# A change to a kernel

A Trainium2 kernel in Tile. Each change is traced through the code before it is run; then its result is given, and at the end why.

## The inputs

From the reference program:

~~~python
D_MODEL = 1024
BATCH = 1
SEQ = 256
DEPTH = 2
MEM_LEN = 256
HEAD_DIM = 64
EPS = 1e-6
A_WIDTH = D_MODEL // 2
A_HEADS = A_WIDTH // HEAD_DIM
MOBA_BLOCK = 256
MOBA_TOPK = 3
MOBA_QCHUNK = 64
B_HEADS = 4
B_VW = D_MODEL // 4
B_DV = B_VW // B_HEADS
B_DK = B_DV // 2
B_KW = B_HEADS * B_DK
GATE_RANK = 16
GATE_TEMP = 16.0
GLA_CHUNK = 64
M_WIDTH = D_MODEL // 4
M_HEADS = 4
M_DH = M_WIDTH // M_HEADS
IN_SPLITS = (A_WIDTH, A_WIDTH, A_WIDTH, A_WIDTH,
             B_KW, B_KW, B_VW, B_VW, GATE_RANK,
             M_WIDTH, M_WIDTH)
IN_PROJ = sum(IN_SPLITS)
N_META = 16
N_MIXERS = 2
POOL_WINDOWS = (2, 4, 8, 16)
N_POOL_GROUPS = len(POOL_WINDOWS)
POOL_GROUP = D_MODEL // N_POOL_GROUPS
DIFF_HEAD_DIM = 64
DIFF_HEADS = D_MODEL // (2 * DIFF_HEAD_DIM)
D_FF = 256 * ((8 * D_MODEL // 3 + 255) // 256)
Q_BLOCK = 128
N_POOL_LAYERS = (DEPTH + 1) // 2
N_ATTN_LAYERS = DEPTH // 2
_drawn_inputs = setup_inputs
def setup_inputs(seed=0):
    out = dict(first_inputs(seed))
    for name, value in second_inputs(seed + 1).items():
        if name != "x":
            out[name + "_2"] = value
    return out
def setup_inputs(seed=0):
    import zlib
    import numpy as np
    out = dict(_drawn_inputs(seed))
    spreads = {}
    factors = {'g_pre': 3.799,
     'g_q_moba': 8.0,
     'g_k_moba': 8.0,
     'b_gate_up': 4.244,
     'g_gla_out': 8.0,
     'g_mem': 8.0,
     'g_q_mem': 8.0,
     'g_k_mem': 8.0,
     'ffn_norm_post_2': 25.008,
     'attn_lambda_q1_2': 141.64,
     'attn_lambda_k1_2': 134.192,
     'attn_lambda_q2_2': 43.041,
     'attn_subln_2': 200.0,
     'ffn_norm_pre_2': 7.192,
     'mix_norm_pre_2': 8.0,
     'mix_norm_post_2': 8.0,
     'pool_b_2': 8.0,
     'pool_scale_2': 5.846}
    for name, (base, spread) in spreads.items():
        noise = np.random.default_rng([zlib.crc32(name.encode()), seed]).standard_normal(out[name].shape)
        drawn = base * np.exp(spread * noise) if base else spread * noise
        out[name] = __import__('jax').numpy.asarray(drawn.astype(out[name].dtype))
    for name, factor in factors.items():
        out[name] = (out[name] * factor).astype(out[name].dtype)
    return out
~~~

## The kernel

This version passes the check below. Parts that the changes do not touch are left out, as marked.

~~~python
import math
from contextlib import ExitStack, contextmanager, nullcontext
import numpy as np
import concourse.bass as bass
import concourse.tile as tile
from concourse import mybir
F32 = mybir.dt.float32
F32R = mybir.dt.float32r
U32 = mybir.dt.uint32
AF = mybir.ActivationFunctionType
OP = mybir.AluOpType
AX = mybir.AxisListType
PSUM = bass.MemoryType.PSUM
D = 1024
S = 256
KD = 8
NMETA = 16
L2 = NMETA + S
FF = 2816
KF = FF // 128
# ... lines 21 to 26 stand in the diff
C_QA, C_KA, C_VA, C_GA, C_QB, C_KB, C_VB, C_GB, C_RB, C_QM, C_GM = (
    0, 512, 1024, 1536, 2048, 2176, 2304, 2560, 2816, 2832, 3088)
def block(name, idx, k, c, w=128):
# ... lines 30 to 39 stand in the diff
    for c in cols:
        for k in range(nk):
            p += block(name, idx, k, c)
    return p
def plan_kouter(name, idx, cols, ks):
    p = []
    for k in ks:
        for c in cols:
            p += block(name, idx, k, c)
    return p
# ... lines 50 to 56 stand in the diff
GP_BD = ()
GATES = (((4, 5), (0, 1), (2, 3), (6, 7)), ((4, 5), (6, 7), (0, 1), (2, 3)))
# ... lines 59 to 77 stand in the diff
        p += plan_cols("w_in", (l,), [(C_GA + 128 * m, C_GB + 128 * (m - 4), C_GM + 128 * (m - 6))[(m > 3) + (m > 5)]
                                      for m in (a, b)], KD)
    if l == 0:
        p += plan_mem(1)
    for g in WOUT_GROUPS:
        p += plan_kouter("w_out", (l,), [128 * m for m in g], WOUT_ORDER[l])
    return p
NG = 3
def plan_ffn(i, j):
    p = []
    for k in range(KD):
        for m in range(NG):
            p += block("ffn_w1_2", (i, j), k, 128 * m)
            p += block("ffn_w3_2", (i, j), k, 128 * m)
    for m in range(NG, KF):
        p += plan_cols("ffn_w1_2", (i, j), (128 * m,), KD)
        p += plan_cols("ffn_w3_2", (i, j), (128 * m,), KD)
    p += plan_cols("ffn_w2_2", (i, j), [128 * m for m in range(KD)], KF)
    return p
def plan_pool():
    p = []
    for g in range(4):
        for k in range(2):
            p += block("pool_w_2", (0, g), k, 0, 256)
    return p
def plan_attn():
    p = plan_kouter("attn_w_qkv_2", (0,), [2048 + 128 * m for m in range(6)], range(KD))
    p += plan_cols("attn_w_qkv_2", (0,), [2048 + 128 * m for m in (6, 7)], KD)
    for m in range(8):
        p += plan_cols("attn_w_qkv_2", (0,), (128 * m, 1024 + 128 * m), KD)
# ... lines 108 to 110 left out
def full_plan():
    p, bounds = plan_first(0) + plan_first(1), []
    for q in (plan_ffn(0, 0), plan_pool(), plan_ffn(0, 1), plan_ffn(1, 0), plan_attn(), plan_ffn(1, 1)):
        p += q
        bounds.append(len(p))
    return p, bounds
def vec_names():
    v = []
    for l in range(2):
        v += [("g_pre", (l,), 8), ("g_mem", (l,), 8), ("ffn_norm_pre_2", (l, 0), 8), ("ffn_norm_pre_2", (l, 1), 8),
              ("ffn_norm_post_2", (l, 0), 8), ("ffn_norm_post_2", (l, 1), 8), ("mix_norm_pre_2", (l,), 8),
              ("mix_norm_post_2", (l,), 8), ("g_q_moba", (l,), 1), ("g_k_moba", (l,), 1), ("g_q_mem", (l,), 1),
              ("g_k_mem", (l,), 1), ("b_gate_up", (l,), 1), ("g_gla_out", (l,), 1)]
    v += [("pool_b_2", (0,), 8), ("pool_scale_2", (0,), 8), ("attn_subln_2", (0,), 1)]
    v += [(f"attn_lambda_{n}_2", (0,), 1) for n in ("q1", "k1", "q2", "k2")]
    return v
VEC = {}
NVEC = 0
for _n, _i, _w in vec_names():
    VEC[_n, _i] = NVEC
    NVEC += _w
class Kern:
    def __init__(self, tc, ctx, io):
        self.tc, self.nc, self.io, self.ctx = tc, tc.nc, io, ctx
        self.uid = 0
        nc = self.nc
# ... lines 137 to 143 stand in the diff
        self.plan, self.bounds = full_plan()
        self.deferred = None
        self.pos = 0
        self.nchunk = -(-len(self.plan) // CH)
        self.chunks = {}
        self.loaded = 0
        self.table("natural_log_exp_and_others")
        self.vec = self.const.tile([128, NVEC + 512], F32, name="vec")
        nc.sync.dma_start(self.vec, io["vecs"])
        self.h = [self.res.tile([128, L2], F32, name=f"h{k}") for k in range(KD)]
        self.xh = [self.res.tile([128, L2], F32R, name=f"xh{k}") for k in range(KD)]
        self.xl = [self.res.tile([128, L2], F32R, name=f"xl{k}") for k in range(KD)]
# ... lines 156 to 162 left out
    def nm(self, s):
        self.uid += 1
        return f"{s}_{self.uid}"
    def gv(self, name, idx, k=0, w=1):
        o = VEC[name, idx] + k
        return self.vec[:, o:o + w]
    def table(self, name):
        self.tc.keep_in_program_order(self.nc.scalar.preload_act_table_set(name))
    def load_chunk(self, n, pieces=1):
        nc = self.nc
        raw = self.wraw.tile([128, CH * 128], F32, name=self.nm("raw"), tag="raw")
# ... lines 174 to 176 left out
        hi = self.whi.tile([128, CH * 128], F32R, name=self.nm("hi"), tag="hi")
        lo = self.wlo.tile([128, CH * 128], F32R, name=self.nm("lo"), tag="lo")
        st = min(w, ST)
        for a in range(0, CH * 128, st):
            s = slice(a, a + st)
# ... lines 182 to 184 left out
    def prefetch(self, n, after=()):
        while self.loaded < min(self.nchunk, n + WB):
# ... lines 187 to 191 left out
    def take(self, n, name):
        while self.plan[self.pos] is None:
            self.pos += 1
        assert self.plan[self.pos][0] == name, (self.plan[self.pos], name)
        c, o = divmod(self.pos, CH)
        assert o + n <= CH
        if o == 0 or c not in self.chunks:
            if c in self.chunks and any(0 < b - self.pos <= DEFER for b in self.bounds):
                self.deferred = c
            else:
                self.prefetch(c)
        self.pos += n
        hi, lo = self.chunks[c]
        s = slice(128 * o, 128 * (o + n))
        return hi[:, s], lo[:, s]
    def mm3(self, out, a, b, start, stop):
        mm = self.nc.tensor.matmul
        mm(out, a[1], b[0], start=start, stop=False)
        mm(out, a[0], b[1], start=False, stop=False)
        mm(out, a[0], b[0], start=False, stop=stop)
    def mm3s(self, outs, ws, x, start, stop):
        mm = self.nc.tensor.matmul
        for out, w in zip(outs, ws):
            mm(out, w[1], x[0], start=start, stop=False)
            mm(out, w[0], x[0], start=False, stop=False)
        for out, w in zip(outs, ws):
            mm(out, w[0], x[1], start=False, stop=stop)
    @contextmanager
    def psum(self, **tags):
        with self.tc.tile_pool(name=self.nm("psum"), bufs=1, space=PSUM, reuse_waits="tile") as p:
            for t, n in tags.items():
                self.banks[t] = p, n
            yield
        for t in tags:
            del self.banks[t]
    def bank(self, tag="mm"):
        p, n = self.banks[tag]
        return p.tile([128, 512], F32, name=self.nm(tag), tag=tag, bufs=n)
    def consts(self):
        nc, c = self.nc, self.const
        t = lambda n, s, dt=F32: c.tile(s, dt, name=n)
        ms = nc.gpsimd.memset
        self.eps = t("eps", [128, 1])
        ms(self.eps, EPS)
        self.eps2 = t("eps2", [128, 1])
        ms(self.eps2, EPS * EPS)
        self.one = t("one", [128, 1])
        ms(self.one, 1.0)
        self.mean = t("mean", [128, 128])
        ms(self.mean, 1.0 / D)
        self.blk = t("blk", [128, 128])
        ms(self.blk, 0.0)
        ms(self.blk[0:64, 0:64], 1.0 / 64)
        ms(self.blk[64:128, 64:128], 1.0 / 64)
        self.mean128 = t("mean128", [128, 128])
        ms(self.mean128, 1.0 / 128)
        self.ident = t("ident", [128, 128])
        ms(self.ident, 1.0)
        nc.gpsimd.affine_select(out=self.ident, in_=self.ident, pattern=[[-1, 128]], compare_op=OP.is_equal,
                                fill=0.0, base=0, channel_multiplier=1)
    def consts_first(self, c):
# ... lines 253 to 263 stand in the diff
        self.hmask = t("hmask", [128, 256])
        ms(self.hmask, 0.0)
        for h in range(4):
            ms(self.hmask[32 * h:32 * h + 32, 64 * h:64 * h + 64], 1.0)
        self.hm4 = t("hm4", [128, 4])
        ms(self.hm4, 0.0)
        for h in range(4):
            ms(self.hm4[32 * h:32 * h + 32, h:h + 1], 1.0)
        self.lmask = {}
        for T in (32, 16, 8, 4, 2, 1):
            m = t(f"lm{T}", [128, 64 // T, T])
            ms(m, 1.0)
            nc.gpsimd.affine_select(out=m, in_=m, pattern=[[-2 * T, 64 // T], [0, T]], compare_op=OP.is_ge, fill=0.0,
                                    base=0, channel_multiplier=1)
            nc.gpsimd.affine_select(out=m, in_=m, pattern=[[2 * T, 64 // T], [0, T]], compare_op=OP.is_ge, fill=0.0,
# ... lines 279 to 281 left out
        d0 = self.t1.tile([128, 512], F32, name="d0", tag="lg", bufs=4)[:, 0:256]
        nc.gpsimd.iota(d0, pattern=[[1, 256]], base=-128, channel_multiplier=-1, allow_small_or_imprecise_dtypes=True)
        nc.gpsimd.affine_select(out=d0, in_=d0, pattern=[[-1, 256]], compare_op=OP.is_ge, fill=-BIG, base=128,
                                channel_multiplier=1)
        for h in range(8):
            nc.gpsimd.tensor_scalar(self.alibi[:, h, :], d0, 2.0 ** (-(h + 1)), None, op0=OP.mult)
    def rsqrt(self, out, src, eps, n, tmp):
        self.nc.scalar.activation(tmp, src, AF.Ln, bias=eps, scale=1.0)
        self.nc.scalar.activation(out, tmp, AF.Exp, bias=0.0, scale=-0.5)
# ... lines 291 to 293 left out
    def split_scaled(self, hi, lo, x, g):
        a = self.nc.scalar.activation(hi, x, AF.Copy, scale=g)
        return a, self.nc.vector.scalar_tensor_tensor(lo, x, g, hi.bitcast(F32), op0=OP.mult, op1=OP.subtract)
    def sumsq(self, src, pool, n, tag, eng, qtag="sq"):
        nc = self.nc
        acc = pool.tile([128, n], F32, name=self.nm("acc"), tag=tag, bufs=1)
        for k, x in enumerate(src):
            if k == 0:
                nc.scalar.activation(acc, x, AF.Square)
            else:
                q = pool.tile([128, n], F32, name=self.nm("sq"), tag=qtag, bufs=2)
                nc.scalar.activation(q, x, AF.Square)
                eng.tensor_add(acc, acc, q)
        return acc
    def first_block(self):
        tc, nc = self.tc, self.nc
        with ExitStack() as ctx:
            P = lambda **k: ctx.enter_context(tc.tile_pool(**k))
            self.c1 = P(name="c1", bufs=1)
            self.p1 = P(name="p1", bufs=1)
            self.t1 = P(name="t1", bufs=2)
            self.consts_first(self.c1)
            ctx.enter_context(self.psum(mm=3, mb=3, gl=2))
# ... lines 317 to 320 left out
    def mem_prep(self, l):
        nc, p1, t1 = self.nc, self.p1, self.t1
        self.mh, self.ml = [], []
        if l == 0:
            t = p1.tile([128, KD, S], F32, name="memt", tag="ga")
            mt = [t[:, k, :] for k in range(KD)]
            nc.sync.dma_start(t, self.io["memt"].rearrange("k p n -> p k n"))
        else:
            mt = []
            for i, (p, tag) in enumerate(((p1, "att"), (t1, "X"))):
                t = p.tile([128, 4, S], F32, name=self.nm("memt"), tag=tag, bufs=1)
                mt += [t[:, k, :] for k in range(4)]
                nc.sync.dma_start(t, self.io["memt"][4 * i:4 * i + 4].rearrange("k p n -> p k n"))
        for k, m in enumerate(mt):
            hi = p1.tile([128, S], F32R, name=self.nm("mh"), tag=f"mh{k}")
            lo = p1.tile([128, S], F32R, name=self.nm("ml"), tag=f"ml{k}")
            self.split_scaled(hi, lo, m, self.gv("g_mem", (l,), k))
            self.mh.append(hi)
            self.ml.append(lo)
            if l == 0:
                if k == 0:
                    acc = t1.tile([128, S], F32, name="macc", tag="xacc", bufs=1)
                    nc.scalar.activation(acc, m, AF.Square)
                else:
                    q = t1.tile([128, S], F32, name=self.nm("mq"), tag="hsq")
                    nc.scalar.activation(q, m, AF.Square)
                    nc.gpsimd.tensor_add(acc, acc, q)
                self.macc = acc
# ... lines 349 to 363 stand in the diff
        nc.scalar.activation(sq, src, AF.Square)
        ps = self.bank("gl")
        nc.tensor.matmul(ps[:, :S], self.blk, sq, start=True, stop=True)
# ... lines 367 to 401 stand in the diff
        nc.scalar.activation(a, x, AF.Abs)
        nc.scalar.activation(a, a, AF.Exp, bias=0.0, scale=-1.0)
        nc.scalar.activation(a, a, AF.Ln, bias=self.one, scale=1.0)
        nc.vector.scalar_tensor_tensor(a, x, 0.0, a, op0=OP.min, op1=OP.subtract)
        nc.scalar.activation(a, a, AF.Exp)
        return a
    def dense(self, name, xh, xl, n, nk, o=0):
        ps = self.bank()
        for k in range(nk):
            w = self.take(1, name)
            self.mm3(ps[:, :n], w, (xh[k][:, o:o + n], xl[k][:, o:o + n]), k == 0, k == nk - 1)
# ... lines 413 to 441 stand in the diff
        h = [t[:, NMETA:] for t in self.h]
        xh = [t[:, NMETA:] for t in self.xh]
        xl = [t[:, NMETA:] for t in self.xl]
        for k in range(KD):
# ... lines 446 to 470 stand in the diff
        kb = p1.tile([128, S], F32, name=self.nm("kb"), tag="kb")
        nc.vector.scalar_tensor_tensor(qb, pqb[:, :S], 32.0 ** -0.5, r, op0=OP.mult, op1=OP.mult)
        nc.vector.tensor_mul(kb, pkb[:, :S], r)
# ... lines 474 to 500 stand in the diff
                    ps = self.dense("w_in", xh, xl, S, KD)
                    nc.vector.tensor_mul(ga[:, m, :], ps[:, :S], r)
                    if m == ms[0]:
                        yield
                sg = self.sigmoid(ga[:, ms[0]:ms[1] + 1, :].rearrange("p m n -> p (m n)"))
                for i, m in enumerate(ms):
# ... lines 507 to 566 stand in the diff
            for steps in ((0,), (1,), (0,), (0, 1), (1,)):
                for i in steps:
                    next(mem[i], None)
                fill(more)
        for _ in more:
            pass
        if l == 0:
            self.mem_prep(1)
            for _ in self.mem_kv(1):
# ... lines 576 to 584 stand in the diff
            for n, k in enumerate(WOUT_ORDER[l]):
                for p in ps:
                    self.mm3(p[:, :S], self.take(1, "w_out"), (ch[k], cl[k]), n == 0, n == KD - 1)
            for m, p in zip(g, ps):
                nc.vector.tensor_add(h[m], h[m], p[:, :S])
    def moba_pair(self, m, q, k, va, out):
        nc, p1, t1 = self.nc, self.p1, self.t1
        R = [slice(64 * e, 64 * e + 64) for e in range(2)]
        ps = [self.bank("mb") for _ in range(2)]
        for a, b, qs in ((0, 128, slice(0, 128)), (128, 384, slice(128, 256))):
            for e in range(2):
                nc.tensor.matmul(ps[e][:, a:b], q[R[e], qs], k[R[e], 0:b - a], start=True, stop=True)
        lgs, pts = [], []
        for e in range(2):
            lg = t1.tile([128, 512], F32, name=self.nm("lg"), tag="lg", bufs=4)
            st = t1.tile([128, 4], F32, name=self.nm("sm"), tag="sm", bufs=4)
            for t, (a, b, c) in enumerate(((0, 128, 128), (128, 384, 0))):
                nc.vector.tensor_tensor_reduce(lg[:, a:b], ps[e][:, a:b], self.alibi[:, 2 * m + e, c:256], -1.0, BIG,
                                               OP.add, OP.min, st[:, t:t + 1])
                nc.scalar.activation(lg[:, a:b], lg[:, a:b], AF.Exp, bias=st[:, t:t + 1], scale=-1.0,
                                     accum_out=st[:, 2 + t:3 + t])
            nc.vector.reciprocal(st[:, 2:4], st[:, 2:4])
            for t, (a, b) in enumerate(((0, 128), (128, 384))):
                nc.vector.tensor_scalar(lg[:, a:b], lg[:, a:b], st[:, 2 + t:3 + t], None, op0=OP.mult)
            lgs.append(lg)
        yield
        for lg in lgs:
            pt = self.bank("mb")
            for b in range(3):
                nc.tensor.transpose(pt[:, 128 * b:128 * b + 128], lg[:, 128 * b:128 * b + 128], self.ident)
            pT = t1.tile([128, 512], F32, name=self.nm("pT"), tag="pT", bufs=2)
            nc.scalar.copy(pT[:, :384], pt[:, :384])
            pts.append(pT)
        yield
        po = self.bank("gl")
        for j in range(2):
# ... lines 621 to 627 stand in the diff
    def mem_pair(self, m, q, k, mv, out):
        nc, p1, t1 = self.nc, self.p1, self.t1
        R = [slice(64 * e, 64 * e + 64) for e in range(2)]
        ps = [self.bank("mb") for _ in range(2)]
        for t in range(2):
            for e in range(2):
                nc.tensor.matmul(ps[e][:, 256 * t:256 * t + 256], q[R[e], 128 * t:128 * t + 128], k[R[e], :],
                                 start=True, stop=True)
        lgs, pts = [], []
        for e in range(2):
            st = t1.tile([128, 4], F32, name=self.nm("sm"), tag="sm", bufs=4)
            nc.vector.tensor_reduce(st[:, 0:2], ps[e].rearrange("p (t n) -> p t n", t=2), axis=AX.X, op=OP.max,
                                    negate=True)
            lg = t1.tile([128, 512], F32, name=self.nm("lg"), tag="lg", bufs=4)
            for t in range(2):
                s = slice(256 * t, 256 * t + 256)
                nc.scalar.activation(lg[:, s], ps[e][:, s], AF.Exp, bias=st[:, t:t + 1], scale=1.0,
                                     accum_out=st[:, 2 + t:3 + t])
            nc.vector.reciprocal(st[:, 2:4], st[:, 2:4])
            for t in range(2):
                s = slice(256 * t, 256 * t + 256)
                nc.vector.tensor_scalar(lg[:, s], lg[:, s], st[:, 2 + t:3 + t], None, op0=OP.mult)
            lgs.append(lg)
        yield
        for lg in lgs:
            pt = self.bank("mb")
            for j in range(2):
                for t in range(2):
                    nc.tensor.transpose(pt[:, 256 * j + 128 * t:256 * j + 128 * t + 128],
                                        lg[:, 256 * t + 128 * j:256 * t + 128 * j + 128], self.ident)
            pT = t1.tile([128, 512], F32, name=self.nm("pT"), tag="pT", bufs=2)
            nc.scalar.copy(pT, pt)
            pts.append(pT)
        yield
        po = self.bank("mb")
        for j in range(2):
# ... lines 664 to 670 stand in the diff
    def gla(self, l, rb, qb, kb, vb):
        nc, p1, t1 = self.nc, self.p1, self.t1
        T1 = lambda n, sh=[128, S], tag=None: t1.tile(sh, F32, name=self.nm(n), tag=tag or n, bufs=1)
        wg = self.vec[0:16, NVEC + 128 * l:NVEC + 128 * l + 128]
        pz = self.bank("gl")
        nc.tensor.matmul(pz[:, :S], wg, rb, start=True, stop=True)
        bg = self.gv("b_gate_up", (l,))
        az = T1("az")
        nc.scalar.activation(az, pz[:, :S], AF.Abs, bias=bg, scale=1.0)
        nc.scalar.activation(az, az, AF.Exp, bias=0.0, scale=-1.0)
        nc.scalar.activation(az, az, AF.Ln, bias=self.one, scale=1.0)
        la = T1("la")
        nc.vector.tensor_scalar(la, pz[:, :S], bg, 0.0, op0=OP.add, op1=OP.min)
        nc.vector.tensor_sub(la, la, az)
        b = T1("b")
        nc.vector.tensor_tensor_scan(b, self.reset, la, 0.0, OP.mult, OP.add)
        eb = T1("eb")
        nc.scalar.activation(eb, b, AF.Exp, bias=0.0, scale=1.0 / 16)
        qe = p1.tile([128, S], F32, name=self.nm("qe"), tag="qe")
        nc.vector.tensor_mul(qe, qb, eb)
        b4 = b.rearrange("p (c t) -> p c t", c=4)
        kd = T1("kd", tag="az")
        nc.vector.tensor_sub(kd.rearrange("p (c t) -> p c t", c=4), b4, b4[:, :, 63:64].to_broadcast([128, 4, 64]))
        nc.scalar.activation(kd, kd, AF.Exp, bias=0.0, scale=-1.0 / 16)
        nc.vector.tensor_mul(kd, kd, kb)
        pt = self.bank("gl")
        for t in range(2):
            nc.tensor.transpose(pt[:, 128 * t:128 * t + 128], kd[:, 128 * t:128 * t + 128], self.ident)
# ... lines 699 to 701 left out
        for c in range(3):
            rows = slice(64 * (c % 2), 64 * (c % 2) + 64)
            pu = self.bank("gl")
            nc.tensor.matmul(pu[:, :S], kT[rows, c // 2, :], vb[rows, c // 2, :], start=True, stop=True)
            s = p1.tile([128, S], F32, name=self.nm("st"), tag=f"st{c}")
            nc.vector.tensor_mul(s, pu[:, :S], self.hmask)
            if c:
                nc.vector.scalar_tensor_tensor(s, st[-1], eb[:, 64 * c + 63:64 * c + 64], s, op0=OP.mult, op1=OP.add)
            st.append(s)
        yield
        TS = (32, 16, 8, 4, 2, 1)
        X = T1("X", [128, 6, S])
        for n, T in enumerate(TS):
            bb = b.rearrange("p (c t) -> p c t", t=2 * T)
            nc.vector.tensor_sub(X[:, n, :].rearrange("p (c t) -> p c t", t=2 * T), bb,
                                 bb[:, :, T - 1:T].to_broadcast([128, S // (2 * T), 2 * T]))
        Xf = X.rearrange("p n t -> p (n t)")
        nc.scalar.activation(Xf, Xf, AF.Abs)
        nc.scalar.activation(Xf, Xf, AF.Exp, bias=0.0, scale=-1.0 / 16)
        yield
        prod = T1("prod", tag="qkr")
        nc.gpsimd.tensor_mul(prod, qb, kb)
        pd = self.bank("gl")
# ... lines 725 to 728 left out
        att = p1.tile([128, 8, 128], F32, name=self.nm("att"), tag="att")
        for g in range(8):
            nc.scalar.activation(att[:, g, :], self.ident, AF.Copy, scale=dc[:, g:g + 1])
        def prepare(n):
            T = TS[n]
            v = X[:, n, :].rearrange("p (c u t) -> p c u t", u=2, t=T)
            for u, src in ((0, kb), (1, qb)):
                (nc.gpsimd if u in GP_MUL else nc.vector).tensor_mul(
                    v[:, :, u, :], v[:, :, u, :], src.rearrange("p (c u t) -> p c u t", u=2, t=T)[:, :, u, :])
            bd = t1.tile([128, 4, S // 2], F32, name=self.nm("bd"), tag="lg", bufs=4)
            (nc.gpsimd if n in GP_BD else nc.vector).tensor_tensor(
                bd.rearrange("p h (c t) -> p h c t", t=T),
                v[:, None, :, 1, :].to_broadcast([128, 4, S // (2 * T), T]),
                self.hm4[:, :, None, None].to_broadcast([128, 4, S // (2 * T), T]), op=OP.mult)
            return bd
        def finish(n, bd):
            T = TS[n]
            ps = self.bank("gl")
            for t in range(2):
                nc.tensor.matmul(ps[:, 256 * t:256 * t + 256], X[:, n, 128 * t:128 * t + 128],
                                 bd[:, :, 64 * t:64 * t + 64], start=True, stop=True)
            nc.vector.copy_predicated(
                att.rearrange("p g (c u t) -> p g c u t", u=2, t=T)[:, :, :, 1, :],
                self.lmask[T].bitcast(U32)[:, None, :, :].to_broadcast([128, 8, 64 // T, T]),
# ... lines 753 to 780 left out
    def rsq(self, out, src, eps, tmp):
        self.nc.scalar.activation(tmp, src, AF.Ln, bias=eps, scale=1.0)
        self.nc.scalar.activation(out, tmp, AF.Exp, bias=0.0, scale=-0.5)
    def boundary(self, fg, pss, g, after, lo=0, cols=False):
        nc, t2 = self.nc, self.t2
        R = lambda t: t[:, lo:]
        W = lambda nme, b=1: t2.tile([128, L2], F32, name=self.nm(nme), tag=nme, bufs=b)
        s, tmp = W("s"), W("ms")
        self.rsq(R(s), pss[:, lo:L2], self.eps, R(tmp))
        acc = W("acc")
        for k in range(KD):
# ... lines 792 to 794 left out
            add = nc.vector.tensor_add(R(h), R(h), R(fg[k])) if k == 0 else add
# ... lines 796 to 810 left out
    def token_scale(self, acc, after, lo=0, cols=False):
# ... lines 812 to 814 left out
        tmp = t2.tile([128, L2], F32, name=self.nm("rt"), tag="ms")
        if cols:
            rc = t2.tile([128, 4], F32, name=self.nm("rc"), tag="rc")
# ... lines 818 to 829 left out
    def branch_out(self, ps, m, gpost, c, lo, st, bias=None, direct=1):
        nc, t2 = self.nc, self.t2
        W = lambda nme, b=1: t2.tile([128, L2], F32, name=self.nm(nme), tag=nme, bufs=b)
        R = lambda t: t[:, lo:]
# ... lines 834 to 838 left out
        else:
            scale, b, sg, bg = bias
# ... lines 841 to 846 left out
            nc.gpsimd.tensor_add(R(st["acc"]), R(st["acc"]), R(q))
# ... lines 848 to 855 left out
    def ffn(self, i, j, scale, lo=0):
# ... lines 857 to 859 left out
        with self.psum(mm=7), self.tc.tile_pool(name=self.nm("ffn"), bufs=1, reuse_waits="tile") as fp:
            fh = [fp.tile([128, L2], F32R, name=self.nm("fh"), tag=f"fh{m}") for m in range(KF)]
            fl = [fp.tile([128, L2], F32R, name=self.nm("fl"), tag=f"fl{m}") for m in range(KF)]
            X = [(self.xh[k][:, lo:], self.xl[k][:, lo:]) for k in range(KD)]
            def act(m, pa, pb):
                W = lambda nme: t2.tile([128, L2], F32, name=self.nm(nme), tag=nme, bufs=2)[:, lo:]
# ... lines 866 to 879 left out
            for m in range(NG, KF):
                pa = self.dense("ffn_w1_2", self.xh, self.xl, n, KD, lo)
                pb = self.dense("ffn_w3_2", self.xh, self.xl, n, KD, lo)
# ... lines 883 to 889 left out
    def pool_mixer(self, scale):
        nc, t2 = self.nc, self.t2
        rc = scale()
        st = {}
        with self.psum(mm=7), self.tc.tile_pool(name="poolp", bufs=1, reuse_waits="tile") as pp:
# ... lines 895 to 932 left out
            for m in range(KD):
# ... lines 934 to 936 left out
                nc.tensor.matmul(ps[:, 16:160], zt[:, 0, f], m1[:, g, :], start=True, stop=False,
                                 skip_group_check=True)
                nc.tensor.matmul(ps[:, 0:32], zt[0:16, 2, f], m0[:, g, :], start=False, stop=False,
                                 skip_group_check=True)
                nc.tensor.matmul(ps[:, 144:272], zt[:, 1, f], m1[:, g, 0:128], start=False, stop=True,
                                 skip_group_check=True)
# ... lines 943 to 946 left out
    def diff_attention(self, scale):
        nc, t2 = self.nc, self.t2
        st_out = {}
        with self.psum(mm=3, at=4), self.tc.tile_pool(name="dap", bufs=1, reuse_waits="tile") as dp, \
                self.tc.tile_pool(name="dat", bufs=2, reuse_waits="tile") as dt:
            cm = dp.tile([128, L2], F32, name="cm")
            nc.gpsimd.memset(cm, 0.0)
            nc.gpsimd.affine_select(out=cm[:, 144:], in_=cm[:, 144:], pattern=[[-1, 128]], compare_op=OP.is_ge,
                                    fill=-BIG, base=0, channel_multiplier=1)
# ... lines 956 to 971 left out
            X = [(self.xh[k], self.xl[k]) for k in range(KD)]
# ... lines 973 to 994 left out
            def head(m):
# ... lines 996 to 1006 left out
                for a, b, qs in ((0, 144, slice(0, 128)), (144, 416, slice(128, 256))):
                    for c in range(2):
                        rows = slice(64 * c, 64 * c + 64)
# ... lines 1010 to 1042 left out
                sq = dt.tile([128, S], F32, name=self.nm("sq"), tag="dsq")
# ... lines 1044 to 1065 left out
            heads = [head(m) for m in range(8)]
# ... lines 1067 to 1077 left out
    def second_block(self):
        nc, tc = self.nc, self.tc
        with ExitStack() as ctx:
            self.t2 = ctx.enter_context(tc.tile_pool(name="t2", bufs=1, reuse_waits="tile"))
# ... lines 1082 to 1086 left out
            acc = self.sumsq(self.h, t2, L2, "acc", nc.gpsimd)
# ... lines 1088 to 1113 left out
def pack(inputs):
    A = {n: np.asarray(v) for n, v in inputs.items()}
    plan, _ = full_plan()
# ... lines 1117 to 1155 left out
~~~

## The check

Each version is built for the chip and then run in the instruction-level simulator with its race detector on. The run must end, and the outputs must be finite and agree with the reference within bounds. A version can fail by a data race, a semaphore race, a deadlock, NaN or inf, wrong values, a read of memory that it has not written, or a refusal by the build. The simulator fills memory that was never written with NaN and refuses most reads of bytes that still belong to an earlier tile. Tile gives a tile its slot at its first write; tiles of one tag take their slots in the order in which the code first writes them, while other ready work may be reordered; a deadlock over slots is found when the kernel is built.

## Change 1, to the kernel above

~~~diff
--- before.py
+++ after.py
@@ -21,6 +21,7 @@
 EPS = 1e-6
 CH = 8
 WB = 6
+RB = 4
 ST = 1024
 BIG = 1e30
 LAMBDA_INIT = 0.8 - 0.6 * math.exp(-0.3)
@@ -30,10 +31,13 @@
     return [(name, idx, 128 * k, c + 128 * n) for n in range(w // 128)]
 def plan_in(l):
     p = []
-    for k in range(KD):
-        p += block("w_in", (l,), k, C_VB, 256)
-        p += block("w_in", (l,), k, C_QB)
-        p += block("w_in", (l,), k, C_KB)
+    for k in range(0, KD, 2):
+        for j in (k, k + 1):
+            p += block("w_in", (l,), j, C_VB, 256)
+            p += block("w_in", (l,), j, C_QM, 256)
+        for j in (k, k + 1):
+            p += block("w_in", (l,), j, C_QB)
+            p += block("w_in", (l,), j, C_KB)
     return p
 def plan_cols(name, idx, cols, nk):
     p = []
@@ -50,7 +54,7 @@
 WOUT_ORDER = ((4, 5, 0, 1, 2, 3, 6, 7), (4, 5, 6, 7, 0, 1, 2, 3))
 GLA_HEAD = 0
 BP = ()
-STATS_K = 5
+STATS_K = 4
 DEFER = 12
 AFTER_K = 3
 GP_MUL = ()
@@ -59,19 +63,15 @@
 WOUT_GROUPS = ((0, 1, 2), (3, 4, 5), (6, 7))
 WO_GROUPS = ((0, 1, 2), (3, 4, 5, 6), (7,))
 def plan_mem(l):
-    p = plan_cols("w_mem_kv", (l,), (0, 128), KD)
+    p = []
     for k in range(KD):
-        p += block("w_mem_kv", (l,), k, 256, 256)
+        p += block("w_mem_kv", (l,), k, 0, 512)
     return p
 def plan_first(l):
     p = plan_in(l)
-    qm = plan_cols("w_in", (l,), [C_QM + 128 * m for m in range(2)], KD)
-    p += qm if l else []
-    p += plan_cols("w_in", (l,), [C_KA + 128 * m for m in range(4)], KD)
-    p += plan_cols("w_in", (l,), [C_QA + 128 * m for m in range(4)], KD)
-    p += [] if l else qm
-    for k in range(KD):
-        p += block("w_in", (l,), k, C_VA, 512)
+    for c in (C_KA, C_QA, C_VA):
+        for k in range(KD):
+            p += block("w_in", (l,), k, c, 512)
     if l == 0:
         p += plan_mem(0)
     for a, b in GATES[l]:
@@ -137,7 +137,7 @@
         P = lambda **k: ctx.enter_context(tc.tile_pool(**k))
         self.const = P(name="const", bufs=1)
         self.res = P(name="res", bufs=1)
-        self.wraw = P(name="wraw", bufs=WB)
+        self.wraw = P(name="wraw", bufs=RB)
         self.whi = P(name="whi", bufs=WB)
         self.wlo = P(name="wlo", bufs=WB)
         self.banks = {}
@@ -253,11 +253,6 @@
         nc = self.nc
         t = lambda n, s, dt=F32: c.tile(s, dt, name=n)
         ms = nc.gpsimd.memset
-        self.hsel = t("hsel", [128, 4, 8])
-        ms(self.hsel, 0.0)
-        for j in range(4):
-            for e in range(2):
-                ms(self.hsel[64 * e:64 * e + 64, j, 2 * j + e:2 * j + e + 1], 1.0 / 64)
         self.reset = t("reset", [128, 256])
         ms(self.reset, 1.0)
         ms(self.reset.rearrange("p (c t) -> p c t", c=4)[:, :, 0:1], 0.0)
@@ -349,15 +344,19 @@
     def stats(self, acc, r, rc):
         nc, t1 = self.nc, self.t1
         ps = self.bank("mb")
-        nc.tensor.matmul(ps[:, :S], self.mean, acc, start=True, stop=True)
+        if r is not None:
+            nc.tensor.matmul(ps[:, :S], self.mean, acc, start=True, stop=True)
         for t in range(2):
             nc.tensor.matmul(ps[:, S + 2 * t:S + 2 * t + 2], acc[:, 128 * t:128 * t + 128], self.mean[:, 0:2],
                              start=True, stop=True)
         tmp = t1.tile([128, S + 4], F32, name=self.nm("st"), tag="st", bufs=1)
-        nc.scalar.activation(tmp, ps[:, :S + 4], AF.Ln, bias=self.eps, scale=1.0)
-        nc.scalar.activation(r, tmp[:, :S], AF.Exp, bias=0.0, scale=-0.5)
-        nc.scalar.activation(rc, tmp[:, S:].rearrange("p (t two) -> p t two", two=2)[:, :, 0], AF.Exp, bias=0.0,
-                             scale=-0.5)
+        o = 0 if r is not None else S
+        nc.scalar.activation(tmp[:, o:], ps[:, o:S + 4], AF.Ln, bias=self.eps, scale=1.0)
+        if r is not None:
+            nc.scalar.activation(r, tmp[:, :S], AF.Exp, bias=0.0, scale=-0.5)
+        nc.scalar.activation(rc[:, 0:2], tmp[:, S:].rearrange("p (t two) -> p t two", two=2)[:, :, 0], AF.Exp,
+                             bias=0.0, scale=-0.5)
+        nc.vector.tensor_scalar(rc[:, 2:4], rc[:, 0:2], 0.125, None, op0=OP.mult)
     def headnorm(self, dst, src, g):
         nc, t1 = self.nc, self.t1
         sq = t1.tile([128, S], F32, name=self.nm("hsq"), tag="hsq")
@@ -367,35 +366,44 @@
         rr = t1.tile([128, S], F32, name=self.nm("hrr"), tag="hrr")
         self.rsqrt(rr, ps[:, :S], self.eps, S, sq)
         nc.vector.scalar_tensor_tensor(dst, src, g, rr, op0=OP.mult, op1=OP.mult)
-    def group_norm(self, tiles, gains):
+    def rows(self, name, x, w, tag="mm"):
+        ps = [self.bank(tag) for _ in range(2)]
+        for k in range(KD):
+            wk = self.take(w, name)
+            for t in range(2):
+                ts = slice(128 * t, 128 * t + 128)
+                self.mm3(ps[t][:, :128 * w], [p[k][:, ts] for p in x], wk, k == 0, k == KD - 1)
+            if k % 2 and k < KD - 1:
+                yield
+        yield ps
+    def row_norm(self, src, n, r, r8):
         nc, t1 = self.nc, self.t1
-        n = len(tiles)
-        ps = self.bank("mb")
-        for j, x in enumerate(tiles):
-            sq = t1.tile([128, S], F32, name=self.nm("gsq"), tag="hsq")
-            nc.scalar.activation(sq, x, AF.Square)
-            for t in range(2):
-                nc.tensor.matmul(ps[:, 8 * t:8 * t + 8], sq[:, 128 * t:128 * t + 128], self.hsel[:, j, :],
-                                 start=j == 0 and t == 0, stop=j == n - 1, skip_group_check=True)
-        v = ps[:, 0:16]
-        y = t1.tile([128, 16], F32, name=self.nm("gy"), tag="gy")
-        a = t1.tile([128, 16], F32, name=self.nm("gn"), tag="gn")
-        self.rsqrt(y, v, self.eps, S, a)
+        w = 64 * n
+        sq = t1.tile([128, 512], F32, name=self.nm("rsq"), tag="pT", bufs=2)[:, :w]
+        nc.scalar.activation(sq, src, AF.Square, scale=r8)
+        v, y, a = (t1.tile([128, 8], F32, name=self.nm(q), tag=q)[:, :n] for q in ("rv", "ry", "ra"))
+        heads = lambda z: z.rearrange("p (h d) -> p h d", h=n)
+        nc.vector.tensor_reduce(v, heads(sq), axis=AX.X, op=OP.add)
+        self.rsqrt(y, v, self.eps, n, a)
         nc.vector.tensor_mul(a, y, y)
         nc.vector.scalar_tensor_tensor(a, v, EPS, a, op0=OP.add, op1=OP.mult)
         nc.vector.scalar_tensor_tensor(y, a, -3.0, y, op0=OP.add, op1=OP.mult)
-        y3 = y.rearrange("p (t h) -> p t h", t=2)
-        for j, (x, g) in enumerate(zip(tiles, gains)):
-            if j % 2 == 0:
-                pb = self.bank("mb")
-                yx = t1.tile([128, 2, 4, 64], F32, name=self.nm("yx"), tag="lg", bufs=4)
-                nc.scalar.activation(yx, y3[:, :, 2 * j:2 * j + 4][:, :, :, None].to_broadcast([128, 2, 4, 64]), AF.Copy,
-                                     scale=-0.5)
-            o = S * (j % 2)
-            for t in range(2):
-                nc.tensor.transpose(pb[:, o + 128 * t:o + 128 * t + 128],
-                                    yx[:, t, 2 * (j % 2):2 * (j % 2) + 2, :].rearrange("p h n -> p (h n)"), self.ident)
-            nc.vector.scalar_tensor_tensor(x, x, g, pb[:, o:o + S], op0=OP.mult, op1=OP.mult)
+        xn = t1.tile([128, 512], F32, name=self.nm("xn"), tag="lg", bufs=4)[:, :w]
+        nc.vector.scalar_tensor_tensor(heads(xn), heads(src), r, y[:, :, None].to_broadcast([128, n, 64]),
+                                       op0=OP.mult, op1=OP.mult)
+        return xn
+    def features(self, xn, n, g, name, tag, bufs=1):
+        nc, out = self.nc, []
+        for j in range(0, n, 2):
+            pb = self.bank(tag)
+            for i in range(2):
+                for t in range(2):
+                    o = 256 * i + 128 * t
+                    nc.tensor.transpose(pb[:, o:o + 128], xn[t][:, 128 * (j + i):128 * (j + i) + 128], self.ident)
+            f = self.p1.tile([128, 512], F32, name=self.nm(name), tag=f"{name}{j // 2}", bufs=bufs)
+            nc.scalar.activation(f, pb, AF.Copy, scale=g)
+            out += [f[:, 0:S], f[:, S:]]
+        return out
     def sigmoid(self, x):
         nc = self.nc
         a = self.t1.tile([128, 2 * S], F32, name=self.nm("sl"), tag="sl", bufs=1)
@@ -413,29 +421,20 @@
         return ps
     def mem_kv(self, l):
         nc, p1, t1 = self.nc, self.p1, self.t1
-        mk = []
         if l == 0:
-            self.rmem = p1.tile([128, S], F32, name="rmem")
-            self.rmemc = p1.tile([128, 2], F32, name="rmemc")
-            self.stats(self.macc, self.rmem, self.rmemc)
-        for m in range(2):
-            ps = self.dense("w_mem_kv", self.mh, self.ml, S, KD)
-            d = p1.tile([128, S], F32, name=self.nm("mk"), tag=f"mk{m}", bufs=2)
-            nc.vector.tensor_mul(d, ps[:, :S], self.rmem)
-            mk.append(d)
-            yield
-        pmv = [self.bank(), self.bank()]
-        for k in range(KD):
-            wv = self.take(2, "w_mem_kv")
-            for t in range(2):
-                ts = slice(128 * t, 128 * t + 128)
-                self.mm3(pmv[t][:, :S], (self.mh[k][:, ts], self.ml[k][:, ts]), wv, k == 0, k == KD - 1)
-            if k % 2 and k < KD - 1:
+            self.rmem = p1.tile([128, 4], F32, name="rmem")
+            self.stats(self.macc, None, self.rmem)
+        for ps in self.rows("w_mem_kv", (self.mh, self.ml), 4):
+            if ps is None:
                 yield
         mv = p1.tile([128, 2, S], F32, name=self.nm("mv"), tag="mv", bufs=2)
+        xn = []
         for t in range(2):
-            nc.scalar.activation(mv[:, t, :], pmv[t][:, :S], AF.Copy, scale=self.rmemc[:, t:t + 1])
-        self.memkv = mk, mv
+            nc.scalar.activation(mv[:, t, :], ps[t][:, S:], AF.Copy, scale=self.rmem[:, t:t + 1])
+            xn.append(self.row_norm(ps[t][:, :S], 4, self.rmem[:, t:t + 1], self.rmem[:, 2 + t:3 + t]))
+        gk = p1.tile([128, 1], F32, name=self.nm("gkm"), tag="gkm", bufs=2)
+        nc.vector.tensor_scalar(gk, self.gv("g_k_mem", (l,)), -0.0625, None, op0=OP.mult)
+        self.memkv = self.features(xn, 2, gk, "mk", "mb", 2), mv
         yield
     def first_layer(self, l):
         nc, p1, t1 = self.nc, self.p1, self.t1
@@ -446,25 +445,26 @@
             self.split_scaled(xh[k], xl[k], h[k], self.gv("g_pre", (l,), k))
         acc = self.sumsq(h, t1, S, "xacc", nc.gpsimd if l else nc.vector, "hsq")
         r = p1.tile([128, S], F32, name=self.nm("r"), tag="r")
-        rc = p1.tile([128, 2], F32, name=self.nm("rc"), tag="rc")
-        gk8 = p1.tile([128, 2], F32, name=self.nm("gk8"), tag="gk8")
-        nc.vector.tensor_scalar(gk8[:, 0:1], self.gv("g_k_moba", (l,)), 0.125, None, op0=OP.mult)
-        nc.vector.tensor_scalar(gk8[:, 1:2], self.gv("g_k_mem", (l,)), 0.125, None, op0=OP.mult)
+        rc = p1.tile([128, 4], F32, name=self.nm("rc"), tag="rc")
+        gains = p1.tile([128, 3], F32, name=self.nm("gains"), tag="gains")
+        for i, (g, c) in enumerate((("g_k_moba", -0.0625), ("g_q_moba", -0.5), ("g_q_mem", -0.5))):
+            nc.vector.tensor_scalar(gains[:, i:i + 1], self.gv(g, (l,)), c, None, op0=OP.mult)
         wrb = [t1.tile([128, 128], F32R, name=self.nm("wrb"), tag=f"wrb{i}", bufs=1) for i in range(2)]
         self.split(wrb[0], wrb[1], self.vec[:, NVEC + 256 + 128 * l:NVEC + 384 + 128 * l])
         prb, pqb, pkb = self.bank(), self.bank(), self.bank()
         pvb = [self.bank("gl"), self.bank("gl")]
-        for k in range(KD):
-            x = (xh[k], xl[k])
-            if k == STATS_K:
+        for k2 in range(0, KD, 2):
+            if k2 == STATS_K:
                 self.stats(acc, r, rc)
-            self.mm3(prb[0:16, :S], [w[:, 16 * k:16 * k + 16] for w in wrb], x, k == 0, k == KD - 1)
-            wv = self.take(2, "w_in")
-            for t in range(2):
-                ts = slice(128 * t, 128 * t + 128)
-                self.mm3(pvb[t][:, :S], (xh[k][:, ts], xl[k][:, ts]), wv, k == 0, k == KD - 1)
-            self.mm3(pqb[:, :S], self.take(1, "w_in"), x, k == 0, k == KD - 1)
-            self.mm3(pkb[:, :S], self.take(1, "w_in"), x, k == 0, k == KD - 1)
+            for k in (k2, k2 + 1):
+                self.mm3(prb[0:16, :S], [w[:, 16 * k:16 * k + 16] for w in wrb], (xh[k], xl[k]), k == 0, k == KD - 1)
+                wv = self.take(4, "w_in")
+                for t in range(2):
+                    ts = slice(128 * t, 128 * t + 128)
+                    self.mm3(pvb[t], (xh[k][:, ts], xl[k][:, ts]), wv, k == 0, k == KD - 1)
+            for k in (k2, k2 + 1):
+                for p in (pqb, pkb):
+                    self.mm3(p[:, :S], self.take(1, "w_in"), (xh[k], xl[k]), k == 0, k == KD - 1)
         rb = t1.tile([128, S], F32, name=self.nm("rb"), tag="qkr", bufs=1)[0:16, :]
         nc.vector.tensor_mul(rb, prb[0:16, :S], r[0:16, :])
         qb = p1.tile([128, S], F32, name=self.nm("qb"), tag="qb")
@@ -474,27 +474,19 @@
         vb = p1.tile([128, 2, S], F32, name=self.nm("vb"), tag="vb")
         for t in range(2):
             nc.scalar.activation(vb[:, t, :], pvb[t][:, :S], AF.Copy, scale=rc[:, t:t + 1])
+        qmr = p1.tile([128, 2, S], F32, name=self.nm("qmr"), tag="qmr")
+        for t in range(2):
+            nc.vector.tensor_scalar(qmr[:, t, :], pvb[t][:, S:], rc[:, t:t + 1], None, op0=OP.mult)
         gla = self.gla(l, rb, qb, kb, vb)
         for _ in range(GLA_HEAD):
             next(gla)
-        def head(out, tag):
-            ps = self.dense("w_in", xh, xl, S, KD)
-            x = p1.tile([128, S], F32, name=self.nm(tag), tag=f"{tag}{len(out)}")
-            nc.vector.tensor_mul(x, ps[:, :S], r)
-            out.append(x)
-            next(gla, None)
-        def values():
-            pva = [self.bank(), self.bank()]
-            for k in range(KD):
-                wv = self.take(4, "w_in")
-                for t in range(2):
-                    ts = slice(128 * t, 128 * t + 128)
-                    self.mm3(pva[t], (xh[k][:, ts], xl[k][:, ts]), wv, k == 0, k == KD - 1)
-                if k % 2 and k < KD - 1:
-                    yield
-            for t in range(2):
-                nc.scalar.activation(va[:, t, :], pva[t], AF.Copy, scale=rc[:, t:t + 1])
-            yield
+        def project(tag="mm"):
+            for ps in self.rows("w_in", (xh, xl), 4, tag):
+                next(gla, None)
+            return ps
+        def heads(ps, i, name, tag):
+            xn = [self.row_norm(ps[t], 8, rc[:, t:t + 1], rc[:, 2 + t:3 + t]) for t in range(2)]
+            return self.features(xn, 4, gains[:, i:i + 1], name, tag)
         def gates():
             for ms in GATES[l]:
                 for m in ms:
@@ -507,60 +499,49 @@
                     nc.gpsimd.tensor_mul(src[m], src[m], ga[:, m, :])
                     nc.vector.tensor_mul(src[m], src[m], sg[:, S * i:S * i + S])
                 yield
-        def mem_norm():
+        def mem_pairs():
             mk, mv = self.memkv
-            self.group_norm(mk + qm, [gk8[:, 1:2]] * 2 + [self.gv("g_q_mem", (l,))] * 2)
+            qm = self.features([self.row_norm(qmr[:, t, :], 4, 1.0, 0.125) for t in range(2)], 2, gains[:, 2:3], "qm",
+                               "mb")
             return [self.mem_pair(m, qm[m], mk[m], mv, src) for m in range(2)]
         src = [None] * 8
-        ka, qa, qm = [], [], []
-        if l:
-            for _ in range(2):
-                head(qm, "qm")
-            mem = mem_norm()
-            for steps in ((), (0,), (1,), (0,)):
-                for i in steps:
-                    next(mem[i])
-                head(ka, "ka")
-            for i in (0, 1):
-                next(mem[i], None)
-        else:
-            for _ in range(4):
-                head(ka, "ka")
-        self.group_norm(ka, [gk8[:, 0:1]] * 4)
+        mem = mem_pairs() if l else []
+        steps = [(0,), (1,), (0,), (0, 1), (1,)]
+        def mem_step():
+            for i in steps.pop(0) if mem and steps else ():
+                next(mem[i])
+        kps = project()
+        mem_step()
+        ka = heads(kps, 0, "ka", "mm")
+        mem_step()
         if l == 0:
             self.mem_prep(0)
-        for m in range(4):
-            head(qa, "qa")
-            if l and m == 0:
-                next(mem[1], None)
-        self.group_norm(qa, [self.gv("g_q_moba", (l,))] * 4)
-        if l == 0:
-            for _ in range(2):
-                head(qm, "qm")
+        qps = project("mb")
+        mem_step()
+        qa = heads(qps, 1, "qa", "mb")
+        mem_step()
+        vps = project()
+        mem_step()
+        va = p1.tile([128, 2, 512], F32, name=self.nm("va"), tag="va")
+        for t in range(2):
+            nc.scalar.activation(va[:, t, :], vps[t], AF.Copy, scale=rc[:, t:t + 1])
         for _ in gla:
             pass
         src[4:6] = self.gla_out
         ga = p1.tile([128, 8, S], F32, name=self.nm("ga"), tag="ga") if l else None
-        va = p1.tile([128, 2, 512], F32, name=self.nm("va"), tag="va")
         def fill(gen, n=1):
             for _ in range(n):
                 next(gen, None)
         moba = [self.moba_pair(m, qa[m], ka[m], va, src) for m in range(4)]
-        work = values()
-        fill(work, 2)
-        if l == 0:
-            more = self.mem_kv(0)
-        else:
-            more = gates()
+        more = gates() if l else self.mem_kv(0)
         for steps in ((0,), (1,), (0,), (2, 0, 1), (3, 1, 2), (2, 3), (3,)):
             for i in steps:
                 next(moba[i], None)
-            if next(work, 1):
-                fill(more)
+            fill(more)
         if l == 0:
             for _ in more:
                 pass
-            mem = mem_norm()
+            mem = mem_pairs()
             ga = p1.tile([128, 8, S], F32, name=self.nm("ga"), tag="ga")
             more = gates()
             fill(more, 2)
@@ -576,9 +557,14 @@
                 pass
         ch, cl = [None] * 8, [None] * 8
         for n, m in enumerate(WOUT_ORDER[l]):
-            tags = (f"mh{m}", f"ml{m}") if l or n > 3 else (f"ka{n}", ("st0", "st1", "st2", "qe")[n])
-            ch[m] = p1.tile([128, S], F32R, name=self.nm("ch"), tag=tags[0])
-            cl[m] = p1.tile([128, S], F32R, name=self.nm("cl"), tag=tags[1])
+            if l or n > 3:
+                ch[m] = p1.tile([128, S], F32R, name=self.nm("ch"), tag=f"mh{m}")
+                cl[m] = p1.tile([128, S], F32R, name=self.nm("cl"), tag=f"ml{m}")
+            else:
+                if n % 2 == 0:
+                    c = p1.tile([128, 2 * S], F32R, name=self.nm("ch"), tag=f"ka{n // 2}")
+                ch[m] = c[:, S * (n % 2):S * (n % 2) + S]
+                cl[m] = p1.tile([128, S], F32R, name=self.nm("cl"), tag=("st0", "st1", "st2", "qe")[n])
             self.split(ch[m], cl[m], src[m])
         for g in WOUT_GROUPS:
             ps = [self.bank("mm" if g[0] == 0 else "mb") for _ in g]
@@ -621,7 +607,7 @@
             for e in range(2):
                 nc.tensor.matmul(po[R[e], 128 * j:256], va[:, j, 64 * (2 * m + e):64 * (2 * m + e) + 64],
                                  pts[e][:, 256 * j:256 + 128 * j], start=j == 0, stop=j == 1)
-        o = p1.tile([128, S], F32, name=self.nm("oa"), tag=f"qa{m}")
+        o = p1.tile([128, S], F32, name=self.nm("oa"), tag=f"oa{m}")
         nc.scalar.copy(o, po[:, :S])
         out[m] = o
         yield
@@ -664,7 +650,7 @@
             for e in range(2):
                 nc.tensor.matmul(po[R[e], 0:256], mv[:, j, 64 * (2 * m + e):64 * (2 * m + e) + 64],
                                  pts[e][:, 256 * j:256 * j + 256], start=j == 0, stop=j == 1)
-        o = p1.tile([128, S], F32, name=self.nm("om"), tag=f"qm{m}")
+        o = p1.tile([128, S], F32, name=self.nm("om"), tag=f"om{m}")
         nc.scalar.copy(o, po[:, :S])
         out[6 + m] = o
         yield
~~~

### Trace

**Step 1. The diff, hunk by hunk.**
- `RB = 4`, and `wraw` gets `bufs=RB`: fewer raw weight slots; `whi` and `wlo` stay at 6.
- `plan_in`: pairs of k, with VB and QM blocks side by side, then QB and KB.
- `STATS_K` 5 to 4.
- `plan_mem`, `plan_first`: 512-wide blocks, k outermost; the separate QM part goes.
- `hsel` removed with `group_norm`, its reader.
- `stats`: optional `r`; `rc` grows to four columns.
- `rows`, `row_norm`, `features` are new: PSUM tags `mm` or `mb`; `t1` tags `pT`, `lg`, `rv`, `ry`, `ra`; `p1` tags by name.
- `mem_kv`: row layout, `rmem` [128,4], `gkm`, `mk0`, `mv`.
- `first_layer`: `gains`, wider `pvb`, `qmr`, `project`, `heads`, `mem_pairs`, `mem_step`; new interleaving.
- `ch`: halves of `ka0`, `ka1`.
- Outputs of the pairs move to tags `oa{m}`, `om{m}`.

**Step 2. Do the plan and the takes agree?** One pair in `plan_in` gives 2+2+2+2 = 8 blocks and then 4 single blocks. Pair 0 fills chunk 0 with two `take(4)` and positions 0–3 of chunk 1 with singles. Pair 1 has `take(4)` at offset 4 of chunk 1 and at offset 0 of chunk 2, then singles at 4–7. No take crosses `assert o + n <= CH`; four pairs give 48 blocks, six chunks. KA, QA and VA are 32 blocks each, and `plan_mem` is 32. The code takes KA, QA, VA and then memory (layer 0) or gates (layer 1), as planned. This closes.

**Step 3. Raw slots.** A raw tile feeds the splits into `hi` and `lo`. Lines 174 to 176 and 182 to 184 are left out, so the readers are not all visible; nothing printed holds a raw tile past its split.

**Step 4. Are the new operands legal, and are their bytes written?** `mm3(pvb[t], ...)` has 512 fp32 columns, one 2 KiB bank, which the Trainium skill gives as the limit of one matmul. `row_norm` reads `src` from PSUM and `y` from SBUF, so one tensor input is in PSUM. With `r is None`, `stats` writes columns 256 to 259 and reads `ps[:, o:S + 4]` with o = 256; `tmp[:, S:]` is the part written. `rc[:, 2:4]` is written in `stats` from `rc[:, 0:2]`, before use. All closed.

**Step 5. Is the arithmetic kept?** `scale=r8` is rc·0.125, so the sum of 64 squares is the mean square. Then `a = y²(v+EPS)` and `y ← (a−3)y` is −2 times a refined 1/sqrt; `features` applies −0.5·g, or −0.0625·g for the keys, which is −0.5·0.125. For qm, `qmr` is already scaled, and `row_norm` gets 1.0 and 0.125. The values agree.

**Step 6. Generators.** `rows` yields None at k = 1, 3, 5 and then the banks: four steps, and the last value is the one returned. `mem_step` pops (0,), (1,), (0,), (0,1), (1,): three steps for each pair, matching three yields. The later `for steps in` rebinds the name after the last `mem_step` call. Closed.

**Step 7. `pT` in layer 0.** `row_norm` takes `tag="pT", bufs=2` from `t1`, the same two slots that `moba_pair` and `mem_pair` use. The fourth `fill(more)` follows steps (2,0,1). There moba 1 has done its second step and holds both `pT` tiles; `mem_kv` then asks for `sq`. The holders are released by moba 1's third step, `po = self.bank("gl")`, later in the code. Does that `po` depend on `sq`? `mem_kv` uses `mm` and `mb`, never `gl`; `va`, the `pT` tiles and a `gl` bank are enough. As `sq` is not ready, the scheduler can place the `po` matmuls first, and the slot comes free. No cycle here.

**Step 8. `pT` in layer 1.** The code order is:
1. `kps = project()`, `mem_step()` = (0,): mem 0, first step.
2. `ka = heads(kps, 0, "ka", "mm")`: two `sq`, done with before the next holders.
3. `mem_step()` = (1,): mem 1, first step.
4. `qps = project("mb")`: two of three `mb` banks.
5. `mem_step()` = (0,): mem 0, second step. Each of two `lg` tiles gets `pt = self.bank("mb")`, copied to a `pT` tile. Both `pT` slots are now held; their only readers are the `po` matmuls of the third step, `pts[e][:, ...]`.
6. `qa = heads(qps, 1, "qa", "mb")`: `row_norm` for t = 0 writes `sq` under tag `pT`, and `features` then writes `pb = self.bank("mb")` twice.
7. `mem_step()` = (0,1): mem 0, third step, `po = self.bank("mb")`.

Can reordering rescue this as in step 7? The chain is:
- `sq` of the first `row_norm` needs a `pT` slot, hence the completed `po` matmuls of mem 0.
- `po` is an `mb` tile whose first write comes in code after both `pb` tiles. Tiles of one tag are first written in code order, so `po` cannot be written before `pb`.
- `pb` is first written by transposes of `xn[t]`; `xn` needs `y`, `y` needs `v`, and `v` is the `tensor_reduce` of `sq`.

So `sq` waits for `po`, `po` for `pb`, and `pb` for `sq`. The cycle is closed with no timing in it.

**Step 9. Could a slot or a tag break the cycle?** The third `mb` bank is free once the two `pt` copies finish, but the tag's order gives it to `pb` first. `sq` and `pT` share pool `t1`, the tag string and `bufs=2`; nothing else releases a `pT` tile. The t = 1 `sq` sits behind t = 0. Mem 1 holds no `pT` yet. The ka heads escape because no `pT` tile was held there and they use `mm`. The finding stands.

**Step 10. `lg` tiles.** In layer 1, mem 0 and mem 1 hold all four during `project("mb")`, while `gla` may ask for `bd`. Mem 0's transposes do not depend on `bd` in the printed lines, so they can go first; the schedule of `prepare` calls is left out. Not needed for the verdict.

**Step 11. Remaining places.** `ch` halves reuse `ka0` and `ka1` after moba is finished. New tags `oa`, `om`, `qmr` add a few KiB, while two raw slots of 4 KiB go.

**Step 12. Weighing.** Plan, arithmetic, operands and written bytes hold. One fault is certain on every schedule: the layer 1 cycle between the `pT` slots and the order of the `mb` tag. A cycle over slots is found when the kernel is built, before any value exists. The forecast is a deadlock.

Verdict before the run: it deadlocks (chance of passing: 6 in 100).

### Result

The version deadlocked.

~~~text
DeadlockException: Deadlock detected!
Tile rsq_585_2732 (needed by I-2733, InstActivation from kernel.py::383) is waiting for a slot of tag 'pT' of pool 't1' (bufs=2); all of that tag's slots are held by pT_582_2723, pT_584_2730.
Tile sl_708_3297 (needed by I-3298, InstActivation from kernel.py::410) is waiting for a slot of tag 'sl' of pool 't1' (bufs=1); all of that tag's slots are held by sl_681_3161.
Tile hi_743_3455 (needed by I-3457, InstTensorCopy from kernel.py::182) is waiting for a slot of tag 'hi' of pool 'whi' (bufs=6); all of that tag's slots are held by hi_679_3132, hi_696_3217, hi_706_3268, hi_713_3317, hi_717_3349, hi_740_3425.
Tile raw_757_3579 (needed by I-3580, InstDMACopy from kernel.py::176) is waiting for a slot of tag 'raw' of pool 'wraw' (bufs=4); all of that tag's slots are held by raw_742_3453, raw_745_3483, raw_751_3519, raw_754_3549.
If the tiles on a line above must be live at the same time, raise bufs= for their tag or give some of them another tag.
  line 1137, in kernel: with _tile.TileContext(nc) as tc:
~~~

## Trying a fix

Step 8 found this cycle. `rsq_585` is the first `sq` of `heads(qps, 1, "qa", "mb")` in layer 1; `pT_582` and `pT_584` are mem 0's, held by `bufs=2`. A slot whose holder is never read later than the next request will do for the square; `sl` is one.

~~~diff
--- before.py
+++ after.py
@@ -380,5 +380,5 @@
         nc, t1 = self.nc, self.t1
         w = 64 * n
-        sq = t1.tile([128, 512], F32, name=self.nm("rsq"), tag="pT", bufs=2)[:, :w]
+        sq = t1.tile([128, 512], F32, name=self.nm("rsq"), tag="sl", bufs=1)[:, :w]
         nc.scalar.activation(sq, src, AF.Square, scale=r8)
         v, y, a = (t1.tile([128, 8], F32, name=self.nm(q), tag=q)[:, :n] for q in ("rv", "ry", "ra"))
~~~

`sl` has the same 512 columns and `bufs=1`, so no space is added. `gates` finishes reading its tile before it yields, and `tensor_reduce` reads `sq` at once, so no holder waits for later code. That breaks the link from `sq` to `po`. What remains is a second cycle over the four `lg` slots, since mem 0, mem 1, `xn` and `bd` share them and part of `gla` is left out; reordering of `finish` should release those. Chance of passing: 81 in 100.

The patched version passed the check.

The run confirms that moving `sq` off `pT` removes the deadlock and that no `lg` cycle stood behind it; the patched version was not run on a chip. The patch cures the fault and keeps every part of the change. It gives up the second slot: all squares of `row_norm` and the sigmoid tiles now take turns on one `sl` slot. Its hope for `finish` rests in part on left-out lines. No other printed place needs mending.

## Why change 1 failed

The deciding rule is that tiles of one tag are first written in code order, a stated build rule and not a chip fact. A free `mb` bank therefore cannot go to mem 0's `po` ahead of the `pb` banks of `features`. Before the change, only `moba_pair` and `mem_pair` used `pT` in the printed lines. The squares of `group_norm` used `hsq`. Its `yx` did take `lg`, but wherever `group_norm` ran, every reader of a pair's `lg` tiles already stood earlier in the code.

On a chip. The build stops while the instructions are being ordered, so no program exists and nothing reaches a chip.

The trace in hindsight. The forecast was right, and step 8 decided it.

One step is false in its words. Step 4: "`row_norm` reads `src` from PSUM". For qm, `src` is `qmr[:, t, :]`, a `p1` tile; it is in PSUM only for the `ka`, `qa` and memory-key calls. The operand is legal either way.

Steps 3 and 10 rested partly on left-out lines and said so. The run of the patched version settles step 10's `lg` doubt for this code order: `xn` still shares `lg` with the pairs and `bd`, and the build finds no deadlock.

To carry over. When scratch is put on a tag that a generator holds across yields, check whether the code run between those yields needs a slot of that tag and, depending on that scratch, first writes a tile of a tag that the generator's releasing step also has to write.
